# A change to a kernel

A Trainium2 kernel in raw Bass. Each change is traced through the code before it is run; then its result is given, and at the end why.

## The inputs

From the reference program:

~~~python
D_MODEL = 1024
BATCH = 1
SEQ = 128
DEPTH = 1
DEC_BATCH = 1
DEC_SEQ = 256
PAST_LEN = 128
GRID_W = 64
D_CONV = D_MODEL
D_RNN = D_MODEL
N_RNN_HEADS = 8
RNN_HEAD_DIM = D_RNN // N_RNN_HEADS
CONV_MIX_W = 3
CONV_MIX_LEFT = 1
RNN_CONV_W = 4
RNN_CONV_LEFT = 2
RG_C = 8.0
N_GROUPS = 4
EXPERTS_PER_GROUP = 8
N_EXPERTS = N_GROUPS * EXPERTS_PER_GROUP
TOP_K = 2
D_EXPERT = 512
EPS = 1e-6
D_IN = 3 * D_CONV + 2 * D_RNN + 2 * D_MODEL
IN_SPLITS = (D_CONV, 2 * D_CONV, 3 * D_CONV, 3 * D_CONV + D_RNN, 3 * D_CONV + 2 * D_RNN,
             3 * D_CONV + 2 * D_RNN + D_MODEL)
F32 = jnp.float32
kernel_name = 'hybrid_conv_rglru_hmoe_diffusion_step'
~~~

The reference program's inputs, by name, type and shape:

~~~text
x_prompt: float32 [1, 128, 1024]
x_sample: float32 [1, 256, 1024]
state_rnn: float32 [1, 1, 2, 1024]
c: float32 [1, 1024]
c_ctx: float32 [1024]
w_ada: float32 [1, 1024, 6144]
b_ada: float32 [1, 6144]
g_norm1: float32 [1, 1024]
g_norm2: float32 [1, 1024]
w_in: float32 [1, 1024, 7168]
conv_w: float32 [1, 3, 1024]
w_conv_out: float32 [1, 1024, 1024]
rnn_conv_w: float32 [1, 4, 1024]
rnn_conv_b: float32 [1, 1024]
w_gate_a: float32 [1, 2, 8, 128, 128]
b_gate_a: float32 [1, 2, 1024]
w_gate_x: float32 [1, 2, 8, 128, 128]
b_gate_x: float32 [1, 2, 1024]
lam: float32 [1, 2, 1024]
w_rnn_out: float32 [1, 1024, 1024]
w_o: float32 [1, 1024, 1024]
w_router_group: float32 [1, 1024, 4]
b_router_group: float32 [1, 4]
w_router_expert: float32 [1, 1024, 32]
b_router_expert: float32 [1, 32]
w1: float32 [1, 32, 1024, 512]
w3: float32 [1, 32, 1024, 512]
w2: float32 [1, 32, 512, 1024]
g_final: float32 [1024]
~~~

## The kernel

This version passes the check below. Parts that the changes do not touch are left out, as marked.

~~~python
from contextlib import ExitStack
import concourse.bass as bass
from concourse import mybir
F32 = mybir.dt.float32
F32R = mybir.dt.float32r
U32 = mybir.dt.uint32
I32 = mybir.dt.int32
ALU = mybir.AluOpType
ACT = mybir.ActivationFunctionType
AX_X = mybir.AxisListType.X
P = 128
EPS = 1e-6
RG_C = 8.0
GRID_W = 64
def layer_program(nc, x_prompt, x_sample, state_rnn, c, c_ctx, w_ada, b_ada, g_norm1, g_norm2, w_in,
# ... lines 16 to 18 left out
    D = w_o.shape[1]
# ... lines 20 to 24 left out
    NG = w_router_group.shape[2]
    NE = w_router_expert.shape[2]
    EG = NE // NG
    FE = w1.shape[3]
    JF = FE // P
    assert NP_TOK == P and D == 1024 and FE == 512 and NS_TOK % GRID_W == 0
    CW = 512
# ... lines 32 to 37 left out
    BANKS = 8
# ... lines 39 to 43 left out
    CAP = 64
    OB = 4
    OC = (T - CAP) // OB
# ... lines 47 to 51 left out
    CVW, RCW, RCB, BGA, BGX, LAM, NPAR = 96, 120, 152, 160, 176, 192, 208
    NPA = 96
# ... lines 54 to 117 left out
    with ExitStack() as ctx:
        def sb(name, shape, dt=F32):
            return ctx.enter_context(nc.sbuf_tensor(name, shape, dt))
        def sem(name):
            return ctx.enter_context(nc.semaphore(name))
        CHUNK = 4 * KD * CW
        HALF = P // 2
        assert CAP == HALF
        TROWS = 80
        XW, ZW = KD * HALF, JF * HALF
# ... lines 128 to 144 left out
        x_T = over("x_T", "ra", [P, KD, HALF])
        zT_buf = over("zT_buf", "ra", [P, ZW], offset=4 * XW)
# ... lines 147 to 160 left out
        ident = sb("ident", [P, P])
        ones = sb("ones", [P, P])
        before = sb("before", [P, P])
# ... lines 164 to 188 left out
        weight_col = sb("weight_col", [CAP, 4])
# ... lines 190 to 193 left out
        bank = [ctx.enter_context(nc.psum_tensor(f"bank{i}", [P, 512], F32)) for i in range(BANKS)]
# ... lines 195 to 199 left out
        both = oh[:, 2 * n_oh:2 * n_oh + TT * NE].rearrange("p (t e) -> p t e", t=TT)
# ... lines 201 to 245 left out
        sil = lru[0:CAP, D + 3 * CW:D + 3 * CW + FE]
        z_rows = xcy[:, 2 * D:2 * D + FE]
        z = z_rows[0:CAP, :].rearrange("t (j p) -> t p j", j=JF)
# ... lines 249 to 251 left out
        oz = slot5[:, 0:JF * OT].rearrange("p (j t) -> p j t", j=JF)
        osil = slot5[:, JF * OT:JF * OT + OT]
# ... lines 254 to 328 left out
        xT_a = sem("x_blocks_by_scalar")
# ... lines 330 to 332 left out
        z_ready = sem("z_ready")
        zT_done = sem("z_transposed")
        zT_in = sem("zT_copied")
# ... lines 336 to 379 left out
        def quarter(q):
            n, m = SPLIT[q // CT], q % CT
            return slot_k(n)[:, :, m * P:(m + 1) * P], \
                subs[:, q % SUBS].rearrange("p x (k n) -> p x k n", k=KD)
        def wait_sub_free(eng, q):
            if q >= SUBS:
                wait_quarter_used(eng, q - SUBS)
        def wait_quarter_used(eng, q):
            kind, half = chunks[SPLIT[q // CT]]
            wait_tile(eng, (kind, CT * half + q % CT))
        def wait_split(eng, q):
            if q < SUBS:
                eng.wait_ge(first_lo, q + 1)
            else:
                eng.wait_ge(lo_p, q - SUBS + 1)
        def write_lo(eng, q, done):
            src, pair = quarter(q)
            eng.wait_ge(hi_ready, q + 1)
            eng.tensor_tensor(pair[:, 1], src, pair[:, 0].bitcast(F32), ALU.subtract).then_inc(done, 1)
        def wait_chunk(eng, n):
            eng.wait_ge(landed[n % SLOTS], 16 * (n // SLOTS + 1))
        def wait_chunk_used(eng, n):
            if chunks[n][0] == "ada":
                wait_tile(eng, ("adaR", chunks[n][1]))
            elif n < NSPLIT:
                if SPLIT.index(n) == 0:
                    wait_split(eng, SUBS - 1)
                wait_split(eng, 4 * SPLIT.index(n) + 3)
            else:
                wait_tile(eng, ("wo", TT - 1, chunks[n][1]))
        def chunk_src(kind, half):
            if kind == "ada":
                return ada_v[:, :, CW * half:CW * (half + 1)]
            if kind in U_COL:
                a = U_COL[kind] + CW * half
                return win_v[:, :, a:a + CW]
            src = {"ya": wco_v, "yb": wro_v, "wo": wo_v}[kind]
            return src[:, :, CW * half:CW * (half + 1)]
        def slot_k(n):
            return ring[:, n % SLOTS, :].rearrange("p (k n) -> p k n", k=KD)
        SPREAD = (3, 5, 7)
        FIRST_T = (4, 5)
        moe_slots = [ring[:, 0, :], ring[:, 1, :], slot5[:, :], slot7[:, :], slot6[:, :], ring[:, 2, :], ring[:, 3, :],
                     gate_w[:, :]]
        moe_landed = [landed[0], landed[1], landed[4], landed[7], landed[6], landed[2], landed[3], landed[5]]
        IN_RING = (0, 1, 5, 6)
        assert NE % LAP == 0 and 3 * LAP % MSLOTS == 0
        def moe_slot(s, w):
            return (3 * s + w) % MSLOTS
        def wait_weights(eng, i, s, w):
            n = moe_slot(s, w)
            before_moe = N1 // SLOTS if n in IN_RING else 0
            eng.wait_ge(moe_landed[n], 16 * (i * (3 * LAP // MSLOTS) + (3 * s + w) // MSLOTS + 1 + before_moe))
        @block.sync
        def _(eng):
            def rows_of(dst, src, sem_):
                eng.dma_start(dst, src).then_inc(sem_, 16)
            eng.dma_start(x_in_rows[:, 0, :], x_prompt[0]).then_inc(x_in, 16)
            eng.dma_start(x_in_rows[:, 1:TT, :], x_sample[0].rearrange("(t p) d -> p t d", p=P)).then_inc(x_in, 16)
            b = par_rows[:, 1, :]
            o = CVW
            for src in (conv_w[0], rnn_conv_w[0]):
                n = src.shape[0] * KD
                rows_of(b[o - CVW:o - CVW + n, :], src.rearrange("w (r p) -> (w r) p", p=P), params_in[1])
                o += n
            rows_of(b[RCB - CVW:RCB - CVW + KD, :], rnn_conv_b[0].rearrange("(r p) -> r p", p=P), params_in[1])
            for at, src in ((BGA, b_gate_a), (BGX, b_gate_x), (LAM, lam)):
                rows_of(b[at - CVW:at - CVW + 2 * KD, :], src[0].rearrange("d (r p) -> (d r) p", p=P),
                        params_in[1])
            for n, (kind, half) in enumerate(chunks):
                if n == 12:
                    rows_of(wr[:, :, 0:NG], w_router_group[0].rearrange("(k p) n -> p k n", p=P), router_in)
                    rows_of(wr[:, :, NG:], w_router_expert[0].rearrange("(k p) n -> p k n", p=P), router_in)
                    rows_of(br[:, 0:NG], b_router_group[0].partition_broadcast(P), bias_in)
                    rows_of(br[:, NG:], b_router_expert[0].partition_broadcast(P), bias_in)
                if n == 6:
                    for x, src in enumerate((w_gate_a, w_gate_x)):
                        for d in range(2):
                            eng.dma_start(gw[:, x, d, :, :], src[0, d].rearrange("h i j -> i h j"))\
                                .then_inc(gate_w_in, 16)
                if n >= SLOTS:
                    wait_chunk_used(eng, n - SLOTS)
                eng.dma_start(slot_k(n), chunk_src(kind, half)).then_inc(landed[n % SLOTS], 16)
            wait_tile(eng, ("yb", KD - 1))
            eng.wait_ge(mod_out, 16)
            def load_mod(v, dst):
                eng.dma_start(dst, mod_rows_v[:, v, :].partition_broadcast(P)).then_inc(mod_in[v], 16)
            load_mod(0, G1)
            load_mod(2, A2)
            load_mod(1, B2)
            def load(e, s, w):
                n = moe_slot(s, w)
# ... lines 472 to 522 left out
            with eng.If(most > CAP):
                with eng.Fori(0, NE) as e:
# ... lines 525 to 527 left out
                    eng.dma_start(ring[:, 2, :].rearrange("p (j n) -> p j n", j=JF),
# ... lines 529 to 537 left out
        def _(eng):
            eng.memset(ident[:, :], 0.0).then_inc(consts, 1)
            eng.memset(ones[:, :], 1.0).then_inc(consts, 1)
            eng.wait_ge(consts, 2)
            eng.affine_select(out=ident[:, :], in_=ident[:, :], compare_op=ALU.not_equal, fill=1.0,
# ... lines 543 to 558 left out
            def weight_column(e, s):
                eng.tensor_copy(weight_col[:, s:s + 1], slot_weight[:, bass.ds(e, 1)]).then_inc(weight_cols, 1)
# ... lines 561 to 567 left out
            def times_gain(t, half):
                cols = slice(half * CW, (half + 1) * CW)
# ... lines 570 to 574 left out
            def token_rows(t):
# ... lines 576 to 578 left out
                eng.tensor_scalar(r[:, 50:52], r[:, 46:48], float(NE // 2), float(CAP - 1), ALU.is_ge, ALU.mult)
                then(eng.tensor_scalar(r[:, 52:54], r[:, 52:54], -1.0, None, ALU.add))
                for k in range(2):
                    eng.tensor_scalar(rank_oh[:, t, k, :, :], iota[:, 0:CAP].unsqueeze(1).to_broadcast([P, 2, CAP]),
                                      r[:, 52 + k:53 + k], r[:, 50 + k:51 + k], ALU.mult, ALU.add)
                for k in range(2):
                    last = eng.tensor_scalar(tok_oh[:, t, k, :], pick[:, t, k, :], tok[:, k, t:t + 1], None,
                                             ALU.mult)
                last.then_inc(places_ready, 1)
            steps = [0]
            def then(ins):
                ins.then_inc(step_p, 1)
                steps[0] += 1
                eng.wait_ge(step_p, steps[0])
            wait_read(eng, ("yb", KD - 1))
            eng.wait_ge(mod_in[2], 16)
            times_gain(0, 0)
            times_gain(0, 1)
            times_gain(1, 0)
            token_rows(0)
            times_gain(1, 1)
            times_gain(2, 0)
            token_rows(1)
            times_gain(2, 1)
            token_rows(2)
            wait_read(eng, ("list",))
            eng.wait_ge(flag_ready, 1)
            for t in range(TT):
                eng.wait_ge(h2_out[t], 16)
            token_column(0, 0)
            eng.wait_ge(xg_used, 1)
            gather(1, 1)
            token_column(1, 1)
            eng.wait_ge(slot_weights, 1)
            for e in range(2):
                weight_column(e, e)
            for e in range(2, 4):
                eng.wait_ge(xg_used, e - 1)
                gather(e, e % 2)
                token_column(e, e)
                weight_column(e, e)
            with eng.Fori(1, NE // 4) as i:
# ... lines 621 to 627 stand in the diff
            most = eng.value_load(flag[0:1, 0:1], min_val=0, max_val=T)
            with eng.If(most > CAP):
                eng.wait_ge(o_list, 1)
                with eng.Fori(0, NE) as e:
                    eng.wait_ge(o_end, e + 1)
                    for b in range(OB):
                        eng.tensor_copy(oidx[b][:, :], olist[:, b, bass.ds(e, 1)]).then_inc(o_idx, 1)
                    eng.wait_ge(o_idx, e * OB + OB)
                    eng.sem_inc(gathers_begun, 1)
                    for b in range(OB):
                        eng.indirect_dma_start(
                            out=oxg[0:OC, b, :], out_offset=None, in_=h2_dram[:, :],
                            in_offset=bass.IndirectOffsetOnAxis(ap=oidx[b][:, 0:1], axis=0),
                            bounds_check=T - 1, oob_is_err=False,
                        ).then_inc(o_xg_in, 16)
                eng.wait_ge(o_yout, 16 * NE * OB)
                eng.wait_ge(o_slots, 1)
                for t in range(TT):
                    for k in range(2):
                        eng.indirect_dma_start(
                            out=yg[:, t, k, :], out_offset=None, in_=oy_dram[:, :],
                            in_offset=bass.IndirectOffsetOnAxis(ap=oslot_u[:, t, k:k + 1], axis=0),
                        ).then_inc(o_yg_in[t], 16)
                eng.wait_ge(o_added, TT)
        @block.tensor
        def _(eng):
            def open_tile(name):
                n = N_OF[name]
                if n >= BANKS:
                    eng.wait_ge(bank_free[n % BANKS], n // BANKS)
                return bank[n % BANKS]
            def transpose_params(j):
                rows = (NPA, NPAR - NPA)[j]
                ps = open_tile(("par", j))
                eng.wait_ge(params_in[j], 16 * (7 if j == 0 else 6))
                eng.transpose(ps[:, 0:rows], par_rows[0:rows, j, :], ident[0:rows, 0:rows])\
                    .then_inc(tile_done, 1)
            def transpose_x(k):
                ps = open_tile(("xT", k))
                eng.wait_ge(xs_ready, TT)
                for t in range(TT):
                    mm = eng.transpose(ps[:, t * P:(t + 1) * P], xs[:, t, k * P:(k + 1) * P], ident[:, :])
# ... lines 670 to 679 left out
            def ada_columns(j):
                ps = open_tile(("adaC", j))
                rows = arow[:, j, :] if j < 4 else arow_late
                eng.wait_ge(selectors, 1)
                wait_read(eng, ("adaR", j))
                for m in range(CT):
                    mm = eng.matmul(ps[:, 2 * m:2 * m + 2], rows[:, m * P:(m + 1) * P], selc[:, :],
                                    start=True, stop=True)
                mm.then_inc(tile_done, 1)
            def transpose_mod():
# ... lines 690 to 693 left out
                eng.transpose(ps[0:2 * 4 * KD, 0:P], mod2[:, :, :, :].rearrange("p c v k -> p (c v k)"), ident[:, :])\
# ... lines 695 to 746 left out
            def constants(b, n):
                for _ in range(n):
                    eng.matmul(bank[b][:, 0:T], ones[:, :], iota[:, :], start=True, stop=True)
# ... lines 750 to 782 left out
            eng.transpose(ps[0:16, 0:P], stc[:, :], ident[:, :]).then_inc(tile_done, 1)
# ... lines 784 to 796 left out
            def transpose_x1(t, half):
                ps = open_tile(("x1T", t, half))
                eng.wait_ge(x1_ready, 2 * t + half + 1)
                for m in range(4):
                    k = 4 * half + m
                    mm = eng.transpose(ps[:, m * P:(m + 1) * P], x_rows[:, t, k * P:(k + 1) * P], ident[:, :])
# ... lines 803 to 812 left out
            def first_rows(t):
                ps = bank[N_OF[("x0",)] % BANKS]
# ... lines 815 to 818 left out
                for half in range(2):
                    mm = eng.matmul(ps[half * HALF:(half + 1) * HALF, :], sel[:, t, :], h2[:, t % 2, half * CW:(half + 1) * CW],
# ... lines 821 to 835 left out
            def list_tokens(ts):
                ps = bank[N_OF[("list",)] % BANKS]
# ... lines 838 to 847 left out
            def out_with_transposes(t, half, *blocks):
                out_rows(t, half, [("x1T", *b) for b in blocks])
# ... lines 850 to 865 left out
            wait_read(eng, ("rank", 1))
            rank_bank = N_OF[("rank", 1)] % BANKS
            constants(rank_bank, 2)
            rank_tokens(2)
            count_tokens()
            first_rows(2)
            constants(rank_bank, 1)
            def banks_read(which):
                for b in which:
                    uses = (len(stream) - b + BANKS - 1) // BANKS
                    eng.wait_ge(bank_free[b], uses)
            def transpose_rows(e, s, land):
                if land is not None:
                    eng.wait_ge(xg_in[s], land)
                else:
                    eng.wait_ge(x0_copied, 1)
                    banks_read((*FIRST_T, N_OF[("x0",)] % BANKS))
                into = (0, 1) if land is not None else FIRST_T
                rows = xg[:, s, :].rearrange("t (p k) -> t k p", k=KD)
                for k in range(KD):
                    b, m = k // 4, k % 4
                    mm = eng.transpose(bank[into[b]][:, m * P:m * P + TROWS], rows[0:TROWS, k, :], ident[0:TROWS, 0:TROWS])
                mm.then_inc(xg_used, 1)
            def sum_weights():
                eng.wait_ge(weights_ready, TT)
                for t in range(TT):
                    for k in range(2):
                        mm = eng.matmul(bank[7][0:CAP, 0:NE], rank_oh[:, t, k, 0, :], pick[:, t, k, :],
                                        start=(t == 0 and k == 0), stop=(t == TT - 1 and k == 1))
                mm.then_inc(weights_done, 1)
            def spread(i, s, e, bs):
                eng.wait_ge(y_lo_done, e + 1)
                eng.wait_ge(onehot_ready, e + 1)
                for b in bs:
                    t, half = b // 2, b % 2
                    if not (isinstance(i, int) and i == 0 and s == 0 and b < 3):
                        eng.wait_ge(gated, e * 6 + (b - 2))
                    elif b == 2:
                        eng.wait_ge(slot_weights, 1)
                    eng.matmul(bank[SPREAD[b % 3]][:, :], token_oh[s % 2][:, t * P:(t + 1) * P], y_hl[:, half, :],
                               start=True, stop=True).then_inc(spread_done, 1)
            def hidden(i, s, e, first, between, last):
# ... lines 908 to 914 stand in the diff
                else:
                    wait_weights(eng, i, s, 0)
                    wait_weights(eng, i, s, 1)
                w1_k, w3_k = (moe_slots[moe_slot(s, w)].rearrange("p (k n) -> p k n", k=KD) for w in range(2))
                ps = bank[2]
                for k in range(KD):
                    if k == 3:
                        between()
                    if last and k == KD // 2:
                        wait_weights(eng, i, s, 0)
                        wait_weights(eng, i, s, 1)
                    eng.matmul(ps[HALF:P, :], x_T[:, k, :], w1_k[:, k, :], start=(k == 0), stop=(k == KD - 1))
# ... lines 927 to 950 stand in the diff
                def spread_before(bs):
                    if not first:
                        spread(i if s else i - 1, (s - 1) % LAP, e - 1, bs)
                hidden(i, s, e, first, (lambda: list_tokens(range(2, 3))) if first else (lambda: spread_before(range(3))), last)
                if first:
                    banks_read(range(BANKS))
                    sum_weights()
                    constants(rank_bank, 2)
                if not last and not first:
                    transpose_rows(e + 1, 1 - s % 2, 16 * (i * (LAP // 2) + (s + 1) // 2 + (1 - s % 2)))
                spread_before(range(3, 6))
                transpose_z(e)
                z_times(i, s, e, first)
                if first:
                    transpose_rows(1, 1, 16)
            banks_read((2,))
            transpose_rows(0, 1, None)
            for s in range(LAP):
                expert(0, s)
            with eng.Fori(1, NE // LAP - 1) as i:
                for s in range(LAP):
                    expert(i, s)
            for s in range(LAP):
                expert(NE // LAP - 1, s, last=(s == LAP - 1))
            eng.wait_ge(last_y_ready, 1)
            eng.wait_ge(onehot_ready, NE)
# ... lines 977 to 983 stand in the diff
                rows = slice(half * HALF, (half + 1) * HALF)
                eng.matmul(bank[LAST_SPREAD[b]][:, :], picked[rows, t * P:(t + 1) * P], last_y[rows, :],
                           start=True, stop=True).then_inc(spread_done, 1)
            eng.wait_ge(flag_ready, 1)
            most = eng.value_load(flag[0:1, 0:1], min_val=0, max_val=T)
            with eng.If(most > CAP):
                eng.wait_ge(added, 6 * NE)
                for b in range(OB):
                    for t in range(TT):
                        for k in range(2):
                            eng.wait_ge(o_onehot, (b * TT + t) * 2 + k + 1)
                            mm = eng.matmul(bank[0][0:OC, b * NE:(b + 1) * NE],
                                            orank[:, b * OC:(b + 1) * OC], tok_oh[:, t, k, :],
                                            start=(t == 0 and k == 0), stop=(t == TT - 1 and k == 1))
                            mm.then_inc(o_table, 1)
                eng.wait_ge(o_list, 1)
                with eng.Fori(0, NE) as e:
                    eng.wait_ge(o_xg_in, e * (16 * OB) + 16 * OB)
                    for b in range(OB):
                        rows = oxg[0:OC, b, :].rearrange("t (p k) -> t k p", k=KD)
                        eng.wait_ge(o_xgT, e * (2 * OB) + 2 * b + 1)
                        for k in range(KD):
                            mm = eng.transpose(bank[k // 4][:, (k % 4) * OC:(k % 4 + 1) * OC],
                                               rows[:, k, :], ident[0:OC, 0:OC])
                        mm.then_inc(o_trans, 1)
                    eng.wait_ge(o_xgT, e * (2 * OB) + 2 * OB + 1)
                    eng.wait_ge(o_landed[0], e * 16 + 16)
                    eng.wait_ge(o_landed[1], e * 16 + 16)
                    for j in range(JF):
                        eng.wait_ge(o_z, e * JF + j + 1)
                        for m in range(2):
                            w = ring[:, m, :].rearrange("p (k n) -> p k n", k=KD)
                            for k in range(KD):
                                mm = eng.matmul(bank[2 + m][:, 0:OT], w[:, k, j * P:(j + 1) * P],
                                                oxgT[:, k, :], start=(k == 0), stop=(k == KD - 1))
                            mm.then_inc(o_prod, 1)
                    eng.wait_ge(o_z, e * JF + JF + 1)
                    eng.wait_ge(o_landed[2], e * 16 + 16)
                    w = ring[:, 2, :].rearrange("p (j n) -> p j n", j=JF)
                    for b in range(OB):
                        eng.wait_ge(o_y, e * (2 * OB) + 2 * b + 1)
                        for half in range(2):
                            for j in range(JF):
                                mm = eng.matmul(bank[4 + half][0:OC, :], oz[:, j, b * OC:(b + 1) * OC],
                                                w[:, j, half * 512:(half + 1) * 512],
                                                start=(j == 0), stop=(j == JF - 1))
                        mm.then_inc(o_down, 1)
        @block.scalar
        def _(eng):
# ... lines 1033 to 1037 left out
            def tile(name):
                n = N_OF[name]
                eng.wait_ge(tile_done, n + 1)
                return bank[n % BANKS], bank_free[n % BANKS]
            fed = [0]
            def feed(last_q):
                while fed[0] <= min(last_q, NQ - 1):
# ... lines 1045 to 1049 left out
                    eng.activation(pair[:, 0], src, ACT.Copy).then_inc(hi_ready, 1)
                    fed[0] += 1
            def ada_copy(j):
# ... lines 1053 to 1060 left out
                eng.activation(dst, ps[:, :], ACT.Copy).then_inc(free, 1)
# ... lines 1062 to 1087 left out
            for name, number in START[2:]:
                if name == "xT":
                    ps, free = tile(("xT", number))
                    eng.activation(xTr[:, number, :], ps[:, 0:T], ACT.Copy).then_inc(free, 1)
                elif name == "adaR":
                    ada_copy(number)
            for k in range(KD):
                eng.wait_ge(h_whole, k + 1)
                eng.activation(h_hl[:, 0, k, :], xTr[:, k, :], ACT.Copy).then_inc(act_hi, 1)
# ... lines 1097 to 1099 left out
            def copy_xr(h):
# ... lines 1101 to 1103 left out
                eng.activation(xrp[:, h % 2, 2:2 + NP_TOK], ps[:, 0:NP_TOK], ACT.Copy)
                eng.activation(xrp[:, h % 2, 2 + S0:2 + TG], ps[:, NP_TOK:T], ACT.Copy)\
# ... lines 1106 to 1138 left out
            def copy_c(half):
                for m in range(CT):
# ... lines 1141 to 1143 left out
                    eng.activation(cpad[:, m, 1:1 + NP_TOK], ps[:, 0:NP_TOK], ACT.Copy)
                    eng.activation(cpad[:, m, 2 + NP_TOK:].rearrange("p (r q) -> p r q", r=ROWS)[:, :, 0:GRID_W],
                                   ps[:, NP_TOK:T].rearrange("p (r q) -> p r q", r=ROWS), ACT.Copy)\
# ... lines 1147 to 1202 left out
            for kind, dst in (("ma", SA), ("mb", SB)):
                for k in range(KD):
# ... lines 1205 to 1209 left out
                    if kind == "mb":
                        eng.wait_ge(hg_ready, KD)
                        eng.activation(hs_hl[:, 0, k, :], hs[:, k, :], ACT.Copy).then_inc(act_hi, 1)
# ... lines 1213 to 1215 left out
            for k in range(KD):
                feed_behind("yb", k)
                if k == CT - 1:
                    ps, free = tile(("modT",))
                    eng.activation(mod_rows, ps[0:2 * 4 * KD, 0:P], ACT.Copy).then_inc(free, 1)
                    wait_read(eng, ("modT",))
                    eng.dma_start(mod_dram[:, :], mod_rows).then_inc(mod_out, 16)
                if k == 2:
                    for kk in range(KD):
                        wait_read(eng, ("b", kk))
                        eng.activation(h_hl[:, 0, kk, :], ya_in[:, kk, :], ACT.Copy).then_inc(act_hi, 1)
# ... lines 1227 to 1230 left out
            eng.activation(st_sb, ps[0:16, 0:P], ACT.Copy).then_inc(free, 1)
# ... lines 1232 to 1234 left out
            def x1_copy(t, half):
# ... lines 1236 to 1238 left out
                eng.activation(x1T[:, 4 * half:4 * half + 4, :].rearrange("p k t -> p (k t)"),
                               ps[:, :], ACT.Copy).then_inc(free, 1)
            def square(t):
                eng.wait_ge(x1_ready, 2 * t + 2)
                eng.activation(row_junk[:, :], x_rows[:, t, :], ACT.Square, accum_out=stat[:, 1, 0, t:t + 1])\
                    .then_inc(ssq_ready, 1)
            def root(t):
                eng.wait_ge(mean_ready, t + 2)
                eng.activation(stat[:, 1, 2, t:t + 1], stat[:, 1, 1, t:t + 1], ACT.Sqrt)\
                    .then_inc(rms_ready, 1)
            def store(t):
                eng.wait_ge(h2_ready, t + 1)
                eng.dma_start(h2_dram[t * P:(t + 1) * P, :], h2[:, t % 2, :]).then_inc(h2_out[t], 16)
            def top_exps(t):
                eng.wait_ge(tops_ready, t + 1)
                eng.activation(rt[:, t, 0:NG], lg[:, t, 0:NG], ACT.Exp, bias=rt[:, t, 32:33],
                               accum_out=rt[:, t, 33:34])
                eng.activation(rt[:, t, 34:35], rt[:, t, 35:36], ACT.Exp).then_inc(texp_ready, 1)
            square(0)
            root(0)
            x1_copy(0, 0)
            x1_copy(0, 1)
            square(1)
            root(1)
            store(0)
            x1_copy(1, 0)
            x1_copy(1, 1)
            store(1)
            x1_copy(2, 0)
            square(2)
            x1_copy(2, 1)
            root(2)
            store(2)
            ps, _ = tile(("x0",))
            eng.wait_ge(h2_out[1], 16)
            eng.activation(xg[0:CAP, 1, 0:CW], ps[0:HALF, :], ACT.Copy).then_inc(x0_copied, 1)
            eng.wait_ge(xg_used, 1)
            eng.activation(x_T[:, 0:4, :], bank[FIRST_T[0]][:, :].rearrange("p (m t) -> p m t", m=4)[:, :, 0:HALF], ACT.Copy)\
                .then_inc(xT_a, 1)
            for t in range(TT):
                top_exps(t)
            def rows_copy(e):
                eng.wait_ge(xg_used, e + 1)
# ... lines 1282 to 1291 stand in the diff
                    eng.wait_ge(spread_done, e * 6)
                for half in range(2):
                    rows = slice(half * HALF, (half + 1) * HALF)
                    eng.activation(y_hl[rows, half, :], bank[4][rows, :], ACT.Copy).then_inc(y_hi_done, 1)
            def expert(i, s, last=False):
# ... lines 1297 to 1303 stand in the diff
                    rows_copy(e + 1)
                zT_copy(e)
                if not last:
                    y_hi(i, s, e)
                if first:
                    rows_copy(1)
            for s in range(LAP):
                expert(0, s)
            with eng.Fori(1, NE // LAP - 1) as i:
                for s in range(LAP):
                    expert(i, s)
            for s in range(LAP):
                expert(NE // LAP - 1, s, last=(s == LAP - 1))
            eng.wait_ge(flag_ready, 1)
            most = eng.value_load(flag[0:1, 0:1], min_val=0, max_val=T)
            with eng.If(most > CAP):
                with eng.Fori(0, NE) as e:
                    for b in range(OB):
                        eng.wait_ge(o_trans, e * OB + b + 1)
                        eng.activation(oxgT[:, 0:4, b * OC:(b + 1) * OC],
                                       bank[0][:, 0:4 * OC].rearrange("p (k t) -> p k t", k=4),
                                       ACT.Copy).then_inc(o_xgT, 1)
                    for j in range(JF):
                        eng.wait_ge(o_prod, e * (2 * JF) + 2 * j + 1)
                        eng.wait_ge(o_z, e * JF + j + 1)
                        eng.activation(osil, bank[2][:, 0:OT], ACT.Silu).then_inc(o_silu, 1)
                    for b in range(OB):
                        eng.wait_ge(o_down, e * OB + b + 1)
                        eng.activation(oy[0:OC, 0:512], bank[4][0:OC, :], ACT.Copy).then_inc(o_y, 1)
                        eng.wait_ge(o_y, e * (2 * OB) + 2 * b + 3)
                        eng.dma_start(oy_rows[e, b * OC:(b + 1) * OC, :], oy[0:OC, :]).then_inc(o_yout, 16)
                        eng.wait_ge(o_yout, e * (16 * OB) + 16 * b + 16)
                    eng.sem_inc(o_end, 1)
                eng.wait_ge(o_added, TT)
            eng.activation(stat[:, 1, 2, 0:1], stat[:, 1, 1, 0:1], ACT.Sqrt)
            for t in range(TT):
                eng.wait_ge(added, 6 * (NE - 1) + 2 * t + 2)
                if t:
                    eng.wait_ge(ssq_ready, 2 * TT + t)
                eng.activation(o_junk, x_rows[:, t, :], ACT.Square, accum_out=stat[:, 2, 0, t:t + 1])\
                    .then_inc(ssq_ready, 1)
                eng.wait_ge(mean_ready, TT + t + 2)
                eng.activation(stat[:, 2, 2, t:t + 1], stat[:, 2, 1, t:t + 1], ACT.Sqrt)\
# ... lines 1347 to 1349 left out
        def _(eng):
# ... lines 1351 to 1355 left out
            def tile(name):
                n = N_OF[name]
                eng.wait_ge(tile_done, n + 1)
                return bank[n % BANKS], bank_free[n % BANKS]
# ... lines 1360 to 1371 left out
            mean_square(0, slice(0, TT))
# ... lines 1373 to 1381 left out
            eng.reduce_sum(selc[:, :], ident[:, :].rearrange("p (g r) -> p r g", g=4)[:, 0:2, :], AX_X)\
                .then_inc(selectors, 1)
            def ada_columns(j):
                ps, free = tile(("adaC", j))
                bias = pT[:, BADA + CT * j:BADA + CT * (j + 1)]
                for cnd in range(2):
# ... lines 1388 to 1391 left out
                    last = eng.tensor_tensor(
                        dst, ps[:, 0:2 * CT].rearrange("p (m c) -> p m c", c=2)[:, :, cnd], bias, ALU.add)
                last.then_inc(free, 1)
# ... lines 1395 to 1405 left out
            for cnd in range(2):
                last = eng.scalar_tensor_tensor(out=A1[:, :, cnd], in0=mod[:, KD:2 * KD, cnd], scalar=1.0,
                                                in1=pT[:, GN1:GN1 + KD], op0=ALU.add, op1=ALU.mult)
            then(last)
# ... lines 1410 to 1413 left out
            for k in range(KD + 1):
                if k < KD:
                    wait_read(eng, ("xT", k))
                    for cnd, (a, b) in enumerate(((0, NP_TOK), (NP_TOK, T))):
                        last = eng.tensor_scalar(xTr[:, k, a:b], xTr[:, k, a:b], A1[:, k, cnd:cnd + 1],
                                                 mod[:, k, cnd:cnd + 1], ALU.mult, ALU.add)
                    last.then_inc(h_whole, 1)
# ... lines 1421 to 1467 left out
            def scans(b):
# ... lines 1469 to 1473 left out
                for hh in range(2):
# ... lines 1475 to 1477 left out
                    last = eng.tensor_tensor_scan(r_b[:, 1, hh, ::-1], a_b[:, 1, hh, ::-1],
                                                  i_b[:, 1, hh, ::-1], pT[:, STB + h:STB + h + 1],
                                                  ALU.mult, ALU.add)
                then(last)
# ... lines 1482 to 1570 left out
            def router_constants():
                ps, free = tile(("rc",))
                eng.wait_ge(bias_in, 32)
                for cnd in range(2):
                    last = eng.tensor_tensor(rc[:, cnd, :], ps[:, 64 * cnd:64 * cnd + NG + NE], br[:, :], ALU.add)
                last.then_inc(free, 1)
# ... lines 1577 to 1592 left out
            def residual(t, half):
                cnd = 0 if t == 0 else 1
                cols = slice(half * CW, (half + 1) * CW)
# ... lines 1596 to 1601 left out
            def mean(t):
                eng.wait_ge(ssq_ready, TT + t + 1)
                mean_square(1, slice(t, t + 1))
# ... lines 1605 to 1616 left out
            def choose(t):
# ... lines 1618 to 1636 left out
                for k in range(2):
                    last = eng.tensor_scalar(pick[:, t, k, :], iota[:, 0:NE], r[:, 46 + k:47 + k], None,
                                             ALU.is_equal)
                then(last)
# ... lines 1641 to 1645 left out
            def weights(t):
# ... lines 1647 to 1652 left out
                for k in range(2):
                    last = eng.tensor_scalar(pick[:, t, k, :], pick[:, t, k, :], wts[:, t, k:k + 1], None, ALU.mult)
                last.then_inc(weights_ready, 1)
            def place(t):
# ... lines 1657 to 1660 left out
                if t == TT - 1:
                    ps0, free0 = tile(("x0",))
                    eng.wait_ge(h2_out[1], 16)
                    eng.tensor_copy(xg[0:CAP, 1, CW:D], ps0[HALF:P, :]).then_inc(free0, 1)
                    eng.wait_ge(xg_used, 1)
                    eng.tensor_copy(x_T[:, 4:8, :], bank[FIRST_T[1]][:, :].rearrange("p (m t) -> p m t", m=4)[:, :, 0:HALF])\
# ... lines 1667 to 1674 left out
                for k in range(2):
                    last = eng.tensor_scalar(rank_oh[:, t, k, :, :], rank_oh[:, t, k, :, :], rank[:, t, k:k + 1],
                                             None, ALU.is_equal)
                last.then_inc(onehots_ready, 1)
# ... lines 1679 to 1709 left out
            eng.tensor_scalar(lists[:, :], ps[0:CAP, 0:NE], float(UNUSED), None, ALU.add).then_inc(free, 1)
            def rows_copy(e):
                eng.wait_ge(xg_used, e + 1)
                eng.tensor_copy(x_T[:, 4:8, :], bank[1][:, :].rearrange("p (m t) -> p m t", m=4)[:, :, 0:HALF])\
                    .then_inc(xT_v, 1)
            def token_onehot(e, s):
                eng.wait_ge(token_cols, e + 1)
                if not (isinstance(e, int) and e < 2):
                    eng.wait_ge(spread_done, e * 6 - 6)
                eng.tensor_scalar(token_oh[s % 2][:, :], iota[:, :], token_col[:, s % 4:s % 4 + 1], None, ALU.is_equal)\
                    .then_inc(onehot_ready, 1)
            def y_lo(e):
                for half in range(2):
                    rows, others = (slice(h * HALF, (h + 1) * HALF) for h in (half, 1 - half))
                    eng.wait_ge(y_hi_done, e * 2 + half + 1)
                    last = eng.tensor_tensor(y_hl[others, half, :], bank[4][rows, :], y_hl[rows, half, :].bitcast(F32),
                                             ALU.subtract)
                last.then_inc(y_lo_done, 1)
            def add_spread(i, s, e, bs):
                def gate(b):
                    t, half = b // 2, b % 2
                    eng.wait_ge(spread_done, e * 6 + b + 1)
                    if not (isinstance(i, int) and i == 0 and s == 0 and b < 3):
                        eng.wait_ge(added, e * 6 + (b - 2))
                    eng.tensor_tensor(y_gated[:, b % 3, :], bank[SPREAD[b % 3]][:, :],
                                      G2[:, 0 if t == 0 else 1, half * CW:(half + 1) * CW], ALU.mult).then_inc(gated, 1)
                def add(b):
                    t, half = b // 2, b % 2
                    eng.wait_ge(gated, e * 6 + b + 1)
                    if not (isinstance(i, int) and i == 0 and s == 0):
                        eng.wait_ge(added, e * 6 + (b - 5))
                    rows = x_rows[:, t, half * CW:(half + 1) * CW]
                    eng.tensor_tensor(rows, rows, y_gated[:, b % 3, :], ALU.add).then_inc(added, 1)
                for b in bs:
                    gate(b)
                for b in bs:
                    add(b)
            def expert(i, s, last=False):
                e = i * LAP + s
                first = isinstance(i, int) and i == 0 and s == 0
                if not first:
                    add_spread(i if s else i - 1, (s - 1) % LAP, e - 1, range(3))
# ... lines 1752 to 1762 stand in the diff
                    add_spread(i if s else i - 1, (s - 1) % LAP, e - 1, range(3, 6))
                token_onehot(e, s)
                if not last:
                    y_lo(e)
                if first:
                    rows_copy(1)
            def gain_of_last():
                eng.wait_ge(xg_used, NE)
                eng.tensor_scalar(late[:, 0:1], slot_token[:, NE - 1:NE], float(P), None, ALU.is_lt)
                then(eng.tensor_scalar(late[:, 1:2], slot_token[:, NE - 1:NE], float(P), None, ALU.is_ge))
                for half in range(2):
                    rows, cols = slice(half * HALF, (half + 1) * HALF), slice(half * CW, (half + 1) * CW)
                    then(eng.tensor_scalar(last_gain[rows, :], G2[rows, 0, cols], late[rows, 0:1], None, ALU.mult))
                    then(eng.scalar_tensor_tensor(out=last_gain[rows, :], in0=G2[rows, 1, cols], scalar=late[rows, 1:2],
                                                  in1=last_gain[rows, :], op0=ALU.mult, op1=ALU.add))
            for t in range(TT):
                weights(t)
            eng.wait_ge(weights_done, 1)
            eng.tensor_copy(slot_weight[:, :], bank[7][0:CAP, 0:NE]).then_inc(slot_weights, 1)
            eng.wait_ge(mod_in[3], 16)
            for s in range(LAP):
                expert(0, s)
            with eng.Fori(1, NE // LAP - 1) as i:
                for s in range(LAP):
                    expert(i, s)
            for s in range(LAP - 1):
                expert(NE // LAP - 1, s)
            gain_of_last()
            expert(NE // LAP - 1, LAP - 1, last=True)
            eng.wait_ge(flag_ready, 1)
            most = eng.value_load(flag[0:1, 0:1], min_val=0, max_val=T)
            eng.wait_ge(y_done, NE)
            eng.tensor_tensor(last_y, bank[4][:, :], last_gain, ALU.mult).then_inc(last_y_ready, 1)
            def add_last(b):
                t, half = b // 2, b % 2
                eng.wait_ge(spread_done, 6 * (NE - 1) + b + 1)
                eng.wait_ge(added, 6 * (NE - 2) + b + 1)
                rows = x_rows[:, t, half * CW:(half + 1) * CW]
                eng.tensor_tensor(rows, rows, bank[LAST_SPREAD[b]][:, :], ALU.add).then_inc(added, 1)
            for b in range(6):
                add_last(b)
            eng.wait_ge(gfin_in, 16)
# ... lines 1805 to 1810 left out
            with eng.If(most > CAP):
# ... lines 1812 to 1822 left out
                eng.tensor_scalar(olist_f, bank[0][0:OC, 0:OB * NE], float(UNUSED), None, ALU.add).then_inc(o_list, 1)
# ... lines 1824 to 1828 left out
                with eng.Fori(0, NE) as e:
                    for b in range(OB):
                        eng.wait_ge(o_xgT, e * (2 * OB) + 2 * b + 2)
                        eng.tensor_copy(oxgT[:, 4:8, b * OC:(b + 1) * OC],
                                        bank[1][:, 0:4 * OC].rearrange("p (k t) -> p k t", k=4))\
                            .then_inc(o_xgT, 1)
                    for j in range(JF):
                        eng.wait_ge(o_silu, e * JF + j + 1)
                        eng.wait_ge(o_prod, e * (2 * JF) + 2 * j + 2)
                        eng.tensor_tensor(oz[:, j, :], bank[3][:, 0:OT], osil, ALU.mult).then_inc(o_z, 1)
                    for b in range(OB):
                        eng.wait_ge(o_y, e * (2 * OB) + 2 * b + 2)
                        eng.tensor_copy(oy[0:OC, 512:D], bank[5][0:OC, :]).then_inc(o_y, 1)
# ... lines 1842 to 1860 left out
            def last_mean(t):
                eng.wait_ge(ssq_ready, 2 * TT + t + 1)
                mean_square(2, slice(t, t + 1))
# ... lines 1864 to 1897 left out
~~~

## The check

Each version is built for the chip and then run in the instruction-level simulator with its race detector on. The run must end, and the outputs must be finite and agree with the reference within bounds. A version can fail by a data race, a semaphore race, a deadlock, NaN or inf, wrong values, a read of memory that it has not written, or a refusal by the build. The simulator fills memory that was never written with NaN and refuses most reads of bytes that still belong to an earlier tile.

## Change 1, to the kernel above

~~~diff
--- before.py
+++ after.py
@@ -621,7 +621,7 @@
                 for s in range(4):
                     eng.wait_ge(xg_used, i * 4 + (s - 1))
                     gather(i * 4 + s, s % 2)
-                    eng.wait_ge(z_ready, i * 4 + (s - 3))
+                    eng.wait_ge(z_ready, i * 8 + 2 * (s - 3))
                     token_column(i * 4 + s, s)
                     weight_column(i * 4 + s, s)
             eng.wait_ge(flag_ready, 1)
@@ -908,7 +908,7 @@
                 eng.wait_ge(xT_a, e + 1)
                 eng.wait_ge(xT_v, e + 1)
                 if not first:
-                    eng.wait_ge(z_ready, e)
+                    eng.wait_ge(z_ready, e * 2)
                 if last:
                     eng.wait_ge(half_landed[0], 16)
                     eng.wait_ge(half_landed[1], 16)
@@ -927,24 +927,27 @@
                     mm = eng.matmul(ps[0:HALF, :], x_T[:, k, :], w3_k[:, k, :], start=(k == 0), stop=(k == KD - 1))
                 mm.then_inc(h13_done, 1)
             def z_times(i, s, e, first):
-                eng.wait_ge(zT_in, e + 1)
+                eng.wait_ge(zT_in, e * 2 + 1)
                 if not first:
                     eng.wait_ge(y_lo_done, e)
                 wait_weights(eng, i, s, 2)
                 w = moe_slots[moe_slot(s, 2)].rearrange("p (j n) -> p j n", j=JF)
                 ps = bank[4]
                 for j in range(JF):
+                    if j == JF // 2:
+                        eng.wait_ge(zT_in, e * 2 + 2)
                     eng.matmul(ps[0:HALF, :], zT_buf[:, j * HALF:(j + 1) * HALF], w[:, j, 0:CW],
                                start=(j == 0), stop=(j == JF - 1))
                     mm = eng.matmul(ps[HALF:P, :], zT_buf[:, j * HALF:(j + 1) * HALF], w[:, j, CW:D],
                                     start=(j == 0), stop=(j == JF - 1))
                 mm.then_inc(y_done, 1)
             def transpose_z(e):
-                eng.wait_ge(z_ready, e + 1)
                 rows = z_rows.rearrange("t (j p) -> t j p", j=JF)
-                for j in range(JF):
-                    mm = eng.transpose(bank[6][:, j * P:j * P + TROWS], rows[0:TROWS, j, :], ident[0:TROWS, 0:TROWS])
-                mm.then_inc(zT_done, 1)
+                for h in range(2):
+                    eng.wait_ge(z_ready, e * 2 + h + 1)
+                    for j in range(h * JF // 2, (h + 1) * JF // 2):
+                        mm = eng.transpose(bank[6][:, j * P:j * P + TROWS], rows[0:TROWS, j, :], ident[0:TROWS, 0:TROWS])
+                    mm.then_inc(zT_done, 1)
             def expert(i, s, last=False):
                 e = i * LAP + s
                 first = isinstance(i, int) and i == 0 and s == 0
@@ -977,7 +980,7 @@
             eng.wait_ge(gated, 6 * (NE - 1))
             eng.wait_ge(xT_a, NE)
             eng.wait_ge(xT_v, NE)
-            eng.wait_ge(z_ready, NE)
+            eng.wait_ge(z_ready, 2 * NE)
             picked = token_oh[(LAP - 1) % 2][:, :].bitcast(F32)
             for b in range(6):
                 t, half = b // 2, b % 2
@@ -1282,10 +1285,12 @@
                 eng.activation(x_T[:, 0:4, :], bank[0][:, :].rearrange("p (m t) -> p m t", m=4)[:, :, 0:HALF], ACT.Copy)\
                     .then_inc(xT_a, 1)
             def zT_copy(e):
-                eng.wait_ge(zT_done, e + 1)
-                eng.activation(zT_buf[:, :].rearrange("p (j t) -> p j t", j=JF),
-                               bank[6][:, :].rearrange("p (j t) -> p j t", j=JF)[:, :, 0:HALF], ACT.Copy)\
-                    .then_inc(zT_in, 1)
+                for h in range(2):
+                    blocks = slice(h * JF // 2, (h + 1) * JF // 2)
+                    eng.wait_ge(zT_done, e * 2 + h + 1)
+                    eng.activation(zT_buf[:, :].rearrange("p (j t) -> p j t", j=JF)[:, blocks, :],
+                                   bank[6][:, :].rearrange("p (j t) -> p j t", j=JF)[:, blocks, 0:HALF], ACT.Copy)\
+                        .then_inc(zT_in, 1)
             def y_hi(i, s, e):
                 eng.wait_ge(y_done, e + 1)
                 if not (isinstance(i, int) and i == 0 and s == 0):
@@ -1297,7 +1302,7 @@
                 e = i * LAP + s
                 eng.wait_ge(h13_done, e + 1)
                 if not (isinstance(i, int) and i == 0 and s == 0):
-                    eng.wait_ge(z_ready, e)
+                    eng.wait_ge(z_ready, e * 2)
                 eng.activation(sil, bank[2][HALF:P, :], ACT.Silu).then_inc(silu_done, 1)
                 first = isinstance(i, int) and i == 0 and s == 0
                 if not last and not first:
@@ -1752,11 +1757,14 @@
                 eng.wait_ge(silu_done, e + 1)
                 eng.wait_ge(weight_cols, e + 1)
                 if not first:
-                    eng.wait_ge(zT_done, e)
-                eng.scalar_tensor_tensor(out=z, in0=bank[2][0:HALF, :].rearrange("t (p j) -> t p j", j=JF),
-                                         scalar=weight_col[:, s % 4:s % 4 + 1],
-                                         in1=sil.rearrange("t (p j) -> t p j", j=JF),
-                                         op0=ALU.mult, op1=ALU.mult).then_inc(z_ready, 1)
+                    eng.wait_ge(zT_done, e * 2)
+                for j in (0, JF // 2):
+                    blocks = slice(j, j + JF // 2)
+                    eng.scalar_tensor_tensor(out=z[:, :, blocks],
+                                             in0=bank[2][0:HALF, :].rearrange("t (p j) -> t p j", j=JF)[:, :, blocks],
+                                             scalar=weight_col[:, s % 4:s % 4 + 1],
+                                             in1=sil.rearrange("t (p j) -> t p j", j=JF)[:, :, blocks],
+                                             op0=ALU.mult, op1=ALU.mult).then_inc(z_ready, 1)
                 if not last and not first:
                     rows_copy(e + 1)
                 if not first:
~~~

### Trace

1. The hunks in diff order.
 - Hunk 1 (GpSimd, the Fori over four experts): the wait on `z_ready` before `token_column` becomes `i * 8 + 2 * (s - 3)`; it guards `token_col` and `weight_col` slots.
 - Hunk 2 (TensorE `hidden`): the wait becomes `z_ready >= e * 2`; it guards bank 2.
 - Hunk 3 (TensorE `z_times`, `transpose_z`): `zT_in` waits become `e * 2 + 1`, and `e * 2 + 2` at j = 2. The transposes into bank 6 split into two pairs, each with its own `z_ready` wait and `zT_done` increment.
 - Hunk 4 (TensorE end): `z_ready >= 2 * NE`.
 - Hunk 5 (ScalarE `zT_copy`): two copies from bank 6 into `zT_buf`, each with a `zT_done` wait and a `zT_in` increment.
 - Hunk 6 (ScalarE `expert`): `z_ready >= e * 2` before Silu writes `sil`.
 - Hunk 7 (VectorE `expert`): `zT_done >= e * 2`, then two `scalar_tensor_tensor` instructions over blocks 0–1 and 2–3, each adding 1 to `z_ready`.

2. Hunk 1 counts. Each expert now adds 2 to `z_ready`, so experts 0..m finished means 2(m+1). For expert 4i+s, slot s of `weight_col` was last used by expert 4i+s-4, whose completion is 2(4i+s-3) = 8i+2(s-3). At i=1, s=0 that is 2, expert 0 complete; at i=1, s=3 it is 8, experts 0..3; at i=7, s=3 it is 56, expert 27. The formula agrees, and both halves have read the scalar column before it is overwritten. This closes.

3. Hunks 2, 4 and 6 counts. Before expert e, `z_ready >= 2e` means both halves of expert e-1 have read bank 2 and `sil`. At e=1 the value is 2; at the last e=NE-1 it is 2NE-2; the end wait is 2NE. Could the first half alone release bank 2 or `sil`? Not with these values, since an odd count never satisfies an even threshold for that expert. Closed.

4. Hunk 7 operands. JF = 512/128 = 4, so `blocks` is 0:2 and then 2:4. `z` is `z_rows[0:CAP, :]` viewed as t p j with column j*128+p. The first instruction writes columns 0–255 and the second 256–511; together they cover what the single instruction wrote. `in0` is bank 2, partitions 0–63, column p*4+j, and `in1` is `sil` on partitions 0–63 with the same view. Shapes are [64, 128, 2] on all three. One PSUM tensor input and one SBUF tensor input is allowed by the Trainium skill's page on PSUM, which limits a Vector instruction to one PSUM tensor input. The output is SBUF. Legal.

5. Does TensorE read z columns while VectorE writes them? `transpose_z` with h=0 waits `z_ready >= 2e+1` and reads `rows[0:TROWS, j, :]` for j = 0, 1, columns 0–255. VectorE is then writing columns 256–511 only. With h=1 the wait is 2e+2 before j = 2, 3. The next expert's first z write waits `zT_done >= 2e` in its own numbering, both pairs of the previous expert. Rows 64–79 are not touched by either instruction. Disjoint and ordered; closed.

6. `zT_buf`, the SBUF side. The first copy writes blocks 0–1, then `zT_in` = 2e+1; `z_times` starts j = 0, 1 there. The second copy writes blocks 2–3, and j = 2 waits `zT_in >= 2e+2`. The matmul for j uses columns j*64..j*64+63, so the reads of blocks 0–1 are disjoint from the write of blocks 2–3. For reuse, ScalarE passed `y_hi` of expert e-1, which waits `y_done >= e`, before `zT_copy(e)`. Closed.

7. Bank 6, the PSUM side, traced for e = 0.
 - VectorE finishes half 0: `z_ready` = 1. TensorE transposes j = 0, 1 into bank 6 columns 0–79 and 128–207, all 128 partitions; `zT_done` = 1.
 - ScalarE passes `eng.wait_ge(zT_done, e * 2 + h + 1)` at 1 and reads bank 6 columns 0–63 and 128–191, all 128 partitions.
 - TensorE goes on to `eng.wait_ge(z_ready, e * 2 + h + 1)` with h = 1, threshold 2. This is satisfied by VectorE alone. It then writes bank 6 columns 256–335 and 384–463.
 Is there anything that makes the second pair of transposes wait for the first copy? The copy's only increment is `zT_in`, and TensorE's next wait on `zT_in` is in `z_times`, called after `transpose_z` returns. VectorE's second `scalar_tensor_tensor` waits for nothing of ScalarE's copy either: it follows the first directly on its queue. So neither the direct path nor the path through VectorE orders the ScalarE read against the TensorE write.

8. Do disjoint columns save it? The Trainium skill's page on PSUM says that any two engines of TensorE, ScalarE and VectorE touching one bank and one 32-partition quadrant at the same time collide, also at disjoint columns, and that the hardware does not arbitrate. Bank 6 is one 2 KiB bank; both accesses span all four quadrants. The split by partition halves seen elsewhere does not apply: in `y_hi`/`y_lo`, ScalarE reads one 64-partition half of bank 4 while VectorE reads the other. In the old code the single `zT_done` came after all four transposes and the single copy came after it, so within one expert bank 6 never had a writer and a reader together.

9. Can the two meet in time? VectorE's second half covers 256 elements from PSUM, about (120 + 256)/0.96 ≈ 390 ns by the skill's rough cycle formula. In that span TensorE runs two transposes and ScalarE starts a copy of 128 elements, about (172 + 128)/1.2 = 250 ns. The second pair's start near 390 ns falls plausibly inside the copy. It repeats for every expert, with varying alignment. Even where one trip misses, nothing orders the pair.

10. The reverse direction: the first pair of expert e against the second copy of expert e-1. TensorE ran `z_times(e-1)`, which waited `zT_in >= 2(e-1)+2`, before `transpose_z(e)`. Ordered, so only the pair inside one expert is exposed.

11. Deadlock and semaphore race. For one expert: VectorE's halves depend on `silu_done`, `weight_cols` and the prior `zT_done`; TensorE's pairs depend on VectorE; the copies depend on TensorE; `z_times` on the copies. No cycle. `z_ready`, `zT_done` and `zT_in` each have one incrementing engine in the printed lines, and their values only rise. Neither suspicion stands.

12. Weighing. Counts, shapes, z columns and `zT_buf` are consistent, so the values in a lucky schedule would be right and no hang is expected. The one fault is step 7: the second pair of TensorE transposes writes bank 6 while ScalarE's first copy may be reading the same bank and quadrants, with no wait between. It can be met first in expert 0. The forecast is a data race in the form of a PSUM bank conflict; the remaining doubt is whether the checker reports same-bank accesses at disjoint columns.

Verdict before the run: it fails with a data race (chance of passing: 10 in 100).

### Result

The version failed with a data race.

~~~text
PsumBankConflict: PSUM bank conflict (core 0): Activation READ(bank6) and the earlier PE WRITE(bank6) both use PSUM bank 6, partitions 0-31, and nothing orders them: the earlier instruction is PE instruction #2110 and engine Activation is only synchronized with PE instructions through #2108.
Prior Instruction I-3329 :  PE Matmult out=[dt.float32@bank6_set+384:[[512, 128], [1, 80]]] in=[dt.float32@ident_set:[[128, 80], [1, 80]], dt.float32@xcy_58_set+2432:[[3096, 80], [1, 128]]] start_tensor_calc=True stop_tensor_calc=True is_transpose=True tile_size=(128, 128) tile_position=(0, 0)  update:S[z_transposed]++1
Current Instruction I-5887 : ACT Activation wait:S[z_transposed]>=1 out=[dt.float32@zT_buf_55_set:[[256, 128], [1, 128]]] in=[dt.float32@bank6_set:[[512, 128], [128, 2], [1, 64]], 0, 1, 0] func=ActivationFunctionType.Copy  update:S[zT_copied]++1
~~~

## Trying a fix

Step 7 found this. PE #2110 is the j = 3 transpose at `bank6` offset 384; the copy waits only for `z_transposed` >= 1, PE #2108. The second pair must wait for `zT_in` at `e * 2 + 1`. Another bank is no easy cure: the expert loop uses all eight.

~~~diff
--- before.py
+++ after.py
@@ -946,4 +946,6 @@
                 for h in range(2):
                     eng.wait_ge(z_ready, e * 2 + h + 1)
+                    if h:
+                        eng.wait_ge(zT_in, e * 2 + h)
                     for j in range(h * JF // 2, (h + 1) * JF // 2):
                         mm = eng.transpose(bank[6][:, j * P:j * P + TROWS], rows[0:TROWS, j, :], ident[0:TROWS, 0:TROWS])
~~~

The second pair now starts after the first copy, and `z_times` still holds the next expert's first pair behind the second copy, so bank 6 alternates strictly. The first copy needs only `zT_done` at `e * 2 + 1`, already raised, and `xg_used` from earlier transposes, so no cycle appears. A later `zT_in` increment follows the counted one on ScalarE. The remaining risk is an old count of `z_ready` or `zT_done` in a left-out line. Chance of passing: 88 in 100.

The patched version passed the check.

The run confirms the cause and that no second fault that the check reports in its run lay behind it; the patched version was not run on a chip. The patch cures the fault, giving up the overlap of the second pair with the first copy. "Must wait for `zT_in`" is too strong: by the printed lines, bank 0 once `xT_a` shows it read would also do. "Needs only" is false: earlier ScalarE lines also wait for `h13_done` and `z_ready`, whose counts do not depend on the second pair, so there is still no cycle.

## Why change 1 failed

The deciding rule is on the Trainium skill's PSUM page: two different engines may not touch one bank and 32-partition quadrant at once, even at disjoint columns. Before the change, one `zT_done` increment followed all four transposes, and `z_times` waited for the one copy, so bank 6 changed hands whole. On a chip, accesses that meet raise `PSUM_COLLISION` and give wrong reads. This kernel's chip run: not run.

The trace in hindsight. Step 7 decided it and holds: the second pair's wait on `z_ready` is satisfied "by VectorE alone". Step 8 holds too and supplies the bank-and-quadrant rule. The result settles the doubt left in step 12: same-bank accesses at disjoint columns are reported. Step 9's overlap in time is an estimate, and the report rests on missing order instead. Step 10 names the wait that also keeps the next expert's first pair in order in the patched version. Step 1 is too broad in saying that the `z_ready` wait guards `token_col`: VectorE reads that slot in `token_onehot`, after the expert's `z_ready` increments, so that wait alone covers only `weight_col`.

To carry over. When a PSUM hand-over between two engines is split into parts with a semaphore step each, check that the producer's next part goes to another bank or to other 32-partition quadrants, or waits for the consumer's read of the earlier part; disjoint columns of one bank and quadrant do not protect it.
